# A change to a kernel

A Trainium2 kernel in raw Bass. Each change is traced through the code before it is run; then its result is given, and at the end why.

## The inputs

From the reference program:

~~~python
D_MODEL = 1024
BATCH = 1
SEQ = 512
DEPTH = 2
BLOCK = 128
RET_HEADS = 4
RET_DIM = 128
SB_HEADS = 8
SB_DIM = 64
DIFF_HEADS = 8
DIFF_DIM = 64
REL_BUCKETS = 32
REL_MAX_DIST = 128
D_FF = 2816
CONV_W = 3
ALPHA = (2 * DEPTH) ** 0.25
BETA = (8 * DEPTH) ** -0.25
LN_EPS = 1e-5
ROPE_BASE = 10000.0
RET_W = RET_HEADS * RET_DIM
SB_W = SB_HEADS * SB_DIM
EVEN_IN = 4 * RET_W + 3 * SB_W
EVEN_SPLITS = [RET_W, 2 * RET_W, 3 * RET_W, 4 * RET_W, 4 * RET_W + SB_W, 4 * RET_W + 2 * SB_W]
DIFF_W = DIFF_HEADS * 2 * DIFF_DIM
ODD_IN = 3 * DIFF_W
N_EVEN = (DEPTH + 1) // 2
N_ODD = DEPTH // 2
DEPTH_2 = 1
MEM_LEN = 256
EPS = 1e-6
SSD_INNER = 2 * D_MODEL
SSD_HEAD_DIM = 64
SSD_HEADS = SSD_INNER // SSD_HEAD_DIM
SSD_GROUPS = 4
SSD_HPG = SSD_HEADS // SSD_GROUPS
SSD_STATE = 128
SSD_CONV = 5
SSD_CHUNK = 128
SSD_XBC = SSD_INNER + 2 * SSD_GROUPS * SSD_STATE
ATTN_HEAD_DIM = 64
ATTN_Q_HEADS = D_MODEL // ATTN_HEAD_DIM
ATTN_KV_HEADS = 4
ATTN_WINDOW = 128
ATTN_BLOCK = 128
def setup_inputs(seed=0):
    out = dict(first_inputs(seed))
    for name, value in second_inputs(seed + 1).items():
        if name != "x":
            out[name + "_2"] = value
    return out
def setup_inputs(seed=0):
    import zlib
    import numpy as np
    out = dict(_drawn_inputs(seed))
    spreads = {}
    factors = {'lam_q1': 8.0,
     'lam_q2': 2.918,
     'lam_k2': 4.496,
     'subln_g': 8.0,
     'conv_b': 4.76,
     'norm_mix_g_2': 3.53,
     'conv_b_2': 3.3,
     'ssd_norm_g_2': 5.574,
     'attn_sink_2': 64.0,
     'norm_xattn_g_2': 8.0,
     'norm_mem_g_2': 8.0,
     'norm_ffn_g_2': 4.266,
     'norm_final_g_2': 8.058,
     'd_skip_2': 8.0}
    for name, (base, spread) in spreads.items():
        noise = np.random.default_rng([zlib.crc32(name.encode()), seed]).standard_normal(out[name].shape)
        drawn = base * np.exp(spread * noise) if base else spread * noise
        out[name] = __import__('jax').numpy.asarray(drawn.astype(out[name].dtype))
    for name, factor in factors.items():
        out[name] = (out[name] * factor).astype(out[name].dtype)
    return out
~~~

## The kernel

This version passes the check below. Parts that the changes do not touch are left out, as marked.

~~~python
import math
from contextlib import ExitStack
import numpy as np
import concourse.bass as bass
from concourse import mybir
F32 = mybir.dt.float32
F32R = mybir.dt.float32r
ALU = mybir.AluOpType
ACT = mybir.ActivationFunctionType
AX_X = mybir.AxisListType.X
ds = bass.ds
P = 128
S = 512
CH = S // P
# ... lines 15 to 18 left out
RET_H, SB_H, DIFF_H = 4, 8, 8
MEM = 256
SSD_TILES, GROUPS = 16, 4
EPS_LN, EPS_RMS = 1e-5, 1e-6
ALPHA = 4 ** 0.25
LAM_INIT = 0.8 - 0.6 * math.exp(-0.3)
NEG = -1e30
RING = 4
BLK = 8
DOWN = (8, 8, 6)
STAGES = [
    ("even_in", 28, (8,)), ("even_out", 8, (8,)), ("up0", 44, (8,)), ("down0", 8, DOWN),
    ("odd_in", 24, (8,)), ("odd_out", 8, (8,)), ("up1", 44, (8,)), ("down1", 8, DOWN),
    ("bcdt", 9, (8,)), ("ssd", 32, (8,)), ("br_ssd", 16, None), ("qkv", 12, (8,)),
    ("br_attn", 16, (8,)), ("mix_out", 8, (8,)), ("xq", 8, (8,)), ("xkv", 16, (8,)),
    ("xout", 8, (8,)), ("ffn_in", 44, (8,)), ("ffn_out", 8, DOWN),
]
UNITS = {"br_ssd": 24}
UB, TB = {}, {}
_u = _t = 0
for _name, _tiles, _blocks in STAGES:
    UB[_name], TB[_name] = _u, _t
    _u += UNITS.get(_name, _tiles * len(_blocks or ()))
    _t += _tiles
N_UNITS = _u
PAR = {}
N_PAR = 0
for _name, _n in [
    ("ln1_g0", 8), ("ln1_b0", 8), ("ln2_g0", 8), ("ln2_b0", 8), ("ln1_g1", 8), ("ln1_b1", 8),
    ("ln2_g1", 8), ("ln2_b1", 8), ("cw0", 132), ("cb0", 44), ("cw1", 132), ("cb1", 44),
    ("subln", 1), ("lq1", 1), ("lk1", 1), ("lq2", 1), ("lk2", 1),
    ("mix_g", 8), ("xattn_g", 8), ("mem_g", 8), ("ffn_g", 8), ("final_g", 8), ("ssd_g", 16),
    ("cw2", 120), ("cb2", 24), ("dtb", 1), ("alog", 1), ("dskip", 16), ("sink", 16), ("eps", 2),
    ("relb", 8),
]:
    PAR[_name] = N_PAR
    N_PAR += _n
CONST = {}
N_CONST = 0
for _name, _n in [("ident", 128), ("ones", 128), ("tri", 128), ("past", 128), ("notpast", 128), ("negones", 128),
                  ("upto", 128), ("onward", 128)]:
    CONST[_name] = N_CONST
    N_CONST += _n
XH, XL = 0, 8
BIG = 16
# ... lines 64 to 69 stand in the diff
    def __getitem__(self, index):
        part, n, *rest = index
        first = n.start if isinstance(n, slice) else n
        for start, count, tensor in self.regions:
            if start <= first < start + count:
                n = slice(n.start - start, n.stop - start) if isinstance(n, slice) else n - start
                return tensor[(part, n, *rest)]
        raise IndexError(first)
    def at(self, first, offset, lo=0, hi=S):
        if isinstance(offset, int):
            return self[:, first + offset, lo:hi]
        start, _, tensor = next(r for r in self.regions if r[0] <= first < r[0] + r[1])
        return tensor[:, ds(offset + (first - start), 1), lo:hi].rearrange("p a n -> p (a n)")
class Units:
    def __init__(self, base, i=0, per=0):
        self.base, self.i, self.per = base, i, per
    def __add__(self, k):
        return Units(self.base + k, self.i, self.per)
    @property
    def slot(self):
        return self.base % RING
    @property
    def count(self):
        return self.i * self.per + self.base
    @property
    def in_slot(self):
        return self.i * (self.per // RING) + self.base // RING
class Tiles:
    def __init__(self, base, i=0, per=0):
        self.base, self.i, self.per = base, i, per
    def __add__(self, k):
        return Tiles(self.base + k, self.i, self.per)
    @property
    def bank(self):
        return self.base % 2
    @property
    def in_bank(self):
        return self.i * (self.per // 2) + self.base // 2
def ffn_stage_numbers(stage):
    return {"up0": 0, "down0": 0, "up1": 1, "down1": 1, "ffn_in": 2, "ffn_out": 2}[stage]
def build(nc, dram, out):
    ctx = ExitStack()
    with ctx:
        base = (nc.sbuf_base + 63) // 64 * 64
        ctx.enter_context(nc.sbuf_tensor("arena_room", [P, N_SLOTS * S + 16], F32))
        def place(name, first, n, dtype):
            return first, n, nc.alloc_sbuf_tensor_at(name, [P, n, S], dtype, offset=base + first * S * 4)
        A = Slots(place("big", BIG, RES - BIG, F32), place("res_tmp", RES, N_SLOTS - RES, F32))
        AR = Slots(place("x_split", XH, BIG, F32R), place("big_r", BIG, RES - BIG, F32R))
# ... lines 119 to 125 left out
        ps = ctx.enter_context(nc.psum_tensor("ps", [P, 6, S], F32))
# ... lines 127 to 132 left out
        def col(name, k=0):
            c = PAR[name] + k
            return par[:, ds(c, 1)] if not isinstance(c, int) else par[:, c:c + 1]
# ... lines 136 to 172 left out
            "w_wt": ("d_wt", 32),
            "x_wt": ("d_wt", 96),
            "w_recip": ("d_recip", 32),
            "x_recip": ("d_recip", 64),
            "w_z": ("d_coef", 32),
        }
        def ev(name):
            name = SHARED.get(name, (name, 0))[0]
            if name not in s:
                s[name] = sem(name)
            return s[name]
        def nth(name, n):
            return n + SHARED[name][1]
        def table_of_exp_and_ln(act):
            act.add_instruction(mybir.InstLoadActFuncSet(
                name=nc.get_next_instruction_name(), act_func_set_id=6, engine=mybir.EngineType.Activation))
        def repeat(eng, n, body, peel=0):
            if n - peel > 1:
                with eng.Fori(0, n - peel) as i:
                    body(i)
            else:
                for i in range(n - peel):
                    body(i)
            for i in range(n - peel, n):
                body(i)
        def load_unit(sp, u, wait=True):
            if wait:
                sp.wait_ge(lo_done, (u + (-RING)).count + 1)
            n = u.count
            src = dram["stream"][n] if isinstance(n, int) else dram["stream"][ds(n, 1)].rearrange("a p n -> p (a n)")
            sp.dma_start(w_raw[:, u.slot], src).then_inc(landed[u.slot], 16)
        def split_hi(act, u):
            if isinstance(u.count, int) and u.count >= N_UNITS:
                return
            act.wait_ge(landed[u.slot], 16 * (u.in_slot + 1))
            if u.base >= RING:
                act.wait_ge(units_used, (u + (-RING)).count + 1)
            act.activation(w_hi[:, u.slot], w_raw[:, u.slot], ACT.Copy).then_inc(hi_done, 1)
        def split_lo(dve, u):
            if isinstance(u.count, int) and u.count >= N_UNITS:
                return
            dve.wait_ge(hi_done, u.count + 1)
            dve.tensor_tensor(w_lo[:, u.slot], w_raw[:, u.slot], w_hi[:, u.slot].bitcast(F32),
                              ALU.subtract).then_inc(lo_done, 1)
# ... lines 217 to 222 stand in the diff
                    if ready is not None:
# ... lines 224 to 232 stand in the diff
        def linear_pe(pe, stage, hi, lo, blocks=(8,), n=S, ready=None):
            tiles = dict((a, b) for a, b, _ in STAGES)[stage]
            def body(i, ready=None):
                for j in range(4):
                    product_tile(pe, Units(UB[stage] + j * len(blocks), i, 4 * len(blocks)),
                                 Tiles(TB[stage] + j, i, 4), hi, lo, blocks, n, None if j else ready)
            if ready is None:
                repeat(pe, tiles // 4, body)
            else:
                body(0, ready)
                with pe.Fori(1, tiles // 4) as i:
                    body(i)
        def tile_done(eng, u, units=1):
            eng.wait_ge(units_used, u.count + units)
        def evacuated(eng, t):
            eng.wait_ge(acc_free[t.bank], t.in_bank + 2)
        def stage_evacuated(eng, stage):
            tiles = dict((a, b) for a, b, _ in STAGES)[stage]
            for k in (2, 1):
                evacuated(eng, Tiles(TB[stage] + tiles - k))
        def ln_pe(pe, c, stage):
            pe.wait_ge(ev("tile_sum"), (KD - 1) * (c + 1))
            pe.matmul(ps[:, 0], ones, A[:, TILE_SUM], start=True, stop=False)
            evacuated(pe, Tiles(TB[stage] + KD - 1))
            pe.matmul(ps[:, 0], ones, A[:, RES + KD - 1], start=False, stop=True).then_inc(ev("ln_sum"), 1)
            for k in range(KD):
                pe.wait_ge(ev("ln_sq"), KD * c + k + 1)
                mm = pe.matmul(ps[:, 1], ones, A[:, TMP + k], start=(k == 0), stop=(k == KD - 1))
            mm.then_inc(ev("ln_var"), 1)
        TILE_SUM = TMP + 7
        def add_tile(dve, c, k, t):
            if k == KD - 1:
                return
            evacuated(dve, t)
            x, total = A[:, RES + k], A[:, TILE_SUM]
            if k == 0:
                dve.tensor_copy(total, x).then_inc(ev("tile_sum"), 1)
            else:
                dve.wait_ge(ev("tile_sum"), (KD - 1) * c + k)
                dve.tensor_tensor(total, total, x, ALU.add).then_inc(ev("tile_sum"), 1)
        def ln_act(act, c, g, b, split=True):
            table_of_exp_and_ln(act)
            for k in range(KD):
                act.wait_ge(ev("ln_centred"), KD * c + k + 1)
                act.activation(A[:, TMP + k], A[:, RES + k], ACT.Square).then_inc(ev("ln_sq"), 1)
            act.wait_ge(ev("ln_var"), c + 1)
            act.activation(ps[:, 1], ps[:, 1], ACT.Ln, bias=col("eps"), scale=1.0 / D).then_inc(ev("ln_log"), 1)
            act.wait_ge(ev("ln_log"), c + 1)
            act.activation(ps[:, 1], ps[:, 1], ACT.Exp, scale=-0.5).then_inc(ev("ln_rstd"), 1)
            for k in range(KD):
                act.wait_ge(ev("ln_scaled"), KD * c + k + 1)
                if split:
                    act.activation(AR[:, XH + k], A[:, RES + k], ACT.Identity, bias=col(b, k)).then_inc(ev("x_hi"), 1)
                else:
                    act.activation(A[:, RES + k], A[:, RES + k], ACT.Identity, bias=col(b, k)).then_inc(ev("ln_x"), 1)
                    act.wait_ge(ev("ln_x"), k + 1)
                    square(act, 0, RES, k)
        def ln_dve(dve, c, g, b, split=True):
            dve.wait_ge(ev("ln_sum"), c + 1)
            for k in range(KD):
                dve.scalar_tensor_tensor(A[:, RES + k], ps[:, 0], -1.0 / D, A[:, RES + k],
                                         ALU.mult, ALU.add).then_inc(ev("ln_centred"), 1)
            dve.wait_ge(ev("ln_rstd"), c + 1)
            for k in range(KD):
                dve.scalar_tensor_tensor(A[:, RES + k], A[:, RES + k], col(g, k), ps[:, 1], ALU.mult,
# ... lines 298 to 304 left out
        def x_lo(dve, count, k, b):
            dve.wait_ge(ev("x_hi"), count + KD + 1)
            dve.scalar_tensor_tensor(AR[:, XL + k], A[:, RES + k], col(b, k), AR[:, XH + k].bitcast(F32),
                                     ALU.add, ALU.subtract).then_inc(ev("x_lo"), 1)
# ... lines 309 to 318 left out
        def input_act(act):
            for k in range(KD):
                act.wait_ge(ev("x_t"), nth("x_t", k + 1))
                act.activation(AR[:, XH + k], ps[:, k % 6], ACT.Copy).then_inc(ev("x_hi"), 1)
        def input_dve(dve):
            for k in range(KD):
                dve.wait_ge(ev("x_hi"), k + 1)
                dve.tensor_tensor(AR[:, XL + k], ps[:, k % 6], AR[:, XH + k].bitcast(F32),
# ... lines 327 to 331 left out
        def even_in_act(act):
# ... lines 333 to 344 left out
            def rest(first, n, func, scale=1.0):
                def body(i):
                    for j in range(4):
# ... lines 348 to 350 left out
                        act.activation(A.at(BIG, 4 * i + (first + j)), acc[t.bank][:], func,
                                       scale=scale).then_inc(acc_free[t.bank], 1)
# ... lines 353 to 358 left out
        def even_in_dve(dve):
            dve.wait_ge(ev("tables_in"), 16)
            for n in range(8):
# ... lines 362 to 368 left out
                dve.tensor_tensor(y, y, x, ALU.add).then_inc(ev("rot_done"), 1)
# ... lines 370 to 393 left out
        def ret_scores_pe(pe, h):
# ... lines 395 to 399 left out
            for c in range(CH):
                mm = pe.matmul(packed(h)[:, OFF[c]:OFF[c] + LEN[c]], A[:, RK + h, c * P:(c + 1) * P],
                               A[:, RQ + h, c * P:S], start=(c < 3), stop=True, skip_group_check=True)
# ... lines 403 to 427 left out
        def ret_act(act):
            table_of_exp_and_ln(act)
            act.wait_ge(ev("bias_out"), 16)
            for pair in PAIRS:
# ... lines 432 to 443 left out
                for h in pair:
                    act.wait_ge(ev("ret_var"), h + 1)
                    act.activation(q(h), ps[:, 3 * (h % 2) + 1], ACT.Ln, bias=col("eps"),
                                   scale=1.0 / P).then_inc(ev("ret_log"), 1)
                for h in pair:
                    act.wait_ge(ev("ret_log"), h + 1)
                    act.activation(q(h), q(h), ACT.Exp, scale=-0.5).then_inc(ev("ret_rstd"), 1)
                for h in pair:
                    act.wait_ge(ev("ret_y"), h + 1)
                    act.activation(AR[:, YH + h], o(h), ACT.Copy).then_inc(ev("y_hi"), 1)
        def ret_dve(dve):
# ... lines 455 to 462 left out
            for pair in PAIRS:
                for h in pair:
                    weights(h)
                for h in pair:
                    o = A[:, TMP + 6 + h % 2]
                    dve.wait_ge(ev("ret_mean"), h + 1)
                    dve.scalar_tensor_tensor(o, ps[:, 3 * (h % 2)], -1.0 / P, o, ALU.mult,
                                             ALU.add).then_inc(ev("ret_d"), 1)
# ... lines 471 to 478 left out
                for h in pair:
                    dve.wait_ge(ev("y_hi"), h + 1)
                    dve.tensor_tensor(AR[:, YL + h], A[:, TMP + 6 + h % 2], AR[:, YH + h].bitcast(F32),
                                      ALU.subtract).then_inc(ev("y_lo"), 1)
        def sb_half(h):
            return slice(64 * (h % 2), 64 * (h % 2) + 64)
# ... lines 485 to 487 left out
        def sb_pe(pe):
            def scores(h):
# ... lines 490 to 494 left out
                for c in range(CH):
                    mm = pe.matmul(packed(h)[:, OFF[c]:OFF[c] + LEN[c]],
                                   A[r, SK + h // 2, c * P:(c + 1) * P], A[r, SQ + h // 2, c * P:S],
                                   start=(c < 3), stop=True, skip_group_check=True)
                mm.then_inc(ev("sb_z"), 1)
            def sums(h):
                pe.wait_ge(ev("sb_sp"), h + 1)
                for c in range(CH):
                    for e in range(c, CH):
                        n = LEN[e]
                        at = OFF[c] + LEN[c] - n
                        mm = pe.matmul(packed(h)[:, at:at + n], tri if e == c else negones,
                                       sb_work(h)[:, OFF[e]:OFF[e] + n], start=False, stop=True,
                                       skip_group_check=True)
                mm.then_inc(ev("sb_arg"), 1)
            def values(h):
# ... lines 511 to 517 left out
                for c in range(CH):
                    mm = pe.matmul(acc[h // 2 % 2][r, c * P:S],
                                   A[:, SV + h // 2, c * P + 64 * (h % 2):c * P + 64 * (h % 2) + 64],
                                   sb_work(h)[:, OFF[c]:OFF[c] + LEN[c]], start=(c == 0), stop=(c == 3),
                                   skip_group_check=True)
# ... lines 523 to 531 left out
        def sb_act(act):
            def softplus(h):
# ... lines 534 to 543 left out
                act.activation(w, w, ACT.Exp, scale=-1.0).then_inc(ev("sb_exp"), 1)
# ... lines 545 to 549 left out
            def result(t):
                act.wait_ge(ev("sb_o"), 2 * t + 2)
                act.activation(AR[:, YH + 4 + t], acc[t % 2][:], ACT.Copy).then_inc(ev("y_hi"), 1)
# ... lines 553 to 559 left out
        def sb_dve(dve):
            def softplus(h):
                w, z = sb_work(h), packed(h)
                dve.wait_ge(ev("sb_log"), h + 1)
                dve.scalar_tensor_tensor(w[:, 0:1280], z[:, 0:1280], 0.0, w[:, 0:1280], ALU.max,
                                         ALU.add).then_inc(ev("sb_softplus"), 1)
# ... lines 566 to 570 left out
            def mask(h):
                dve.wait_ge(ev("sb_arg"), h + 1)
                for c in range(CH):
                    d = packed(h)[:, OFF[c]:OFF[c] + P]
                    ins = dve.tensor_tensor(d, d, notpast, ALU.add)
                ins.then_inc(ev("sb_neg"), 1)
            def result(t):
                dve.wait_ge(ev("y_hi"), RET_H + t + 1)
                dve.tensor_tensor(AR[:, YL + 4 + t], acc[t % 2][:], AR[:, YH + 4 + t].bitcast(F32),
# ... lines 580 to 595 left out
        def residual_x(dve, n):
            dve.tensor_tensor(A.at(RES, n), AR.at(XH, n).bitcast(F32), AR.at(XL, n).bitcast(F32),
                              ALU.add).then_inc(ev("resid_x"), 1)
        def mixer_out_dve(dve, stage, c):
            for n in range(KD):
# ... lines 601 to 604 left out
                dve.scalar_tensor_tensor(A[:, RES + n], A[:, RES + n], ALPHA, acc[t.bank][:],
                                         ALU.mult, ALU.add).then_inc(acc_free[t.bank], 1)
# ... lines 607 to 613 left out
        def conv_up_act(act, stage):
            f = ffn_stage_numbers(stage)
            def body(i):
                for q in range(2):
                    up, gate, act_gate, prod = pair_work(q)
                    for m, x in ((0, up), (1, gate)):
# ... lines 620 to 623 left out
                        act.activation(x, acc[t.bank][:], ACT.Identity, bias=col(f"cb{f}", tile),
                                       scale=col(f"cw{f}", tile + 88)).then_inc(ev("conv_now"), 1)
# ... lines 626 to 630 left out
                    act.activation(AR.at(GH, 2 * i + q), prod, ACT.Copy).then_inc(ev("g_hi"), 1)
            repeat(act, 11, body)
        def conv_up_dve(dve, stage):
            f = ffn_stage_numbers(stage)
            def body(i):
                for q in range(2):
                    up, gate, act_gate, prod = pair_work(q)
                    for m, x in ((0, up), (1, gate)):
# ... lines 639 to 644 left out
                        dve.scalar_tensor_tensor(x[:, 1:S], a[:, 0:S - 1], col(f"cw{f}", tile + 44), x[:, 1:S],
                                                 ALU.mult, ALU.add).then_inc(ev("conv_tap1"), 1)
                        dve.wait_ge(ev("conv_tap1"), c + 1)
                        dve.scalar_tensor_tensor(x[:, 2:S], a[:, 0:S - 2], col(f"cw{f}", tile), x[:, 2:S],
                                                 ALU.mult, ALU.add).then_inc(acc_free[t.bank], 1)
# ... lines 650 to 656 left out
                    dve.tensor_tensor(AR.at(GL, 2 * i + q), prod, AR.at(GH, 2 * i + q).bitcast(F32),
# ... lines 658 to 673 left out
        def down_dve(dve, stage, c=None):
            for n in range(KD):
                u, t = Units(UB[stage] + 3 * n), Tiles(TB[stage] + n)
                x = A[:, RES + n]
                if c is not None:
# ... lines 679 to 682 left out
                if c is not None:
                    dve.wait_ge(ev("resid_x"), KD * c + n + 1)
                dve.scalar_tensor_tensor(x, x, ALPHA if c is not None else 1.0, acc[t.bank][:],
                                         ALU.mult, ALU.add).then_inc(acc_free[t.bank], 1)
                split_lo(dve, u + (RING + 2))
                if c is not None:
# ... lines 689 to 697 left out
        def bias_pe(pe):
            pe.wait_ge(ev("onehot_in"), 16)
            pe.wait_ge(ev("x_lo"), KD)
            for b in range(2):
                mm = pe.matmul(ps[0:8, b, 0:320], par[0:33, PAR["relb"]:PAR["relb"] + 8],
                               two_slots(ONEHOT, slice(0, 33))[:, 320 * b:320 * b + 320], start=True, stop=True)
# ... lines 704 to 706 left out
        def bias_act(act):
            act.wait_ge(ev("bias_row"), 1)
            act.activation(two_slots(BIAS_ROW, slice(0, 8)).rearrange("p (b n) -> p b n", b=2), ps[0:8, 0:2, 0:320],
# ... lines 710 to 712 left out
        def bias_dve(dve):
# ... lines 714 to 720 left out
            dve.tensor_scalar(NEG_LAM, small[:, 12:13], -LAM_INIT, None, ALU.add).then_inc(ev("lam"), 1)
# ... lines 722 to 725 left out
        def copy_tiles_act(act, stage, first, n, base, scale=1.0):
            def body(i):
                for j in range(4):
# ... lines 729 to 731 left out
                    act.activation(A.at(base, 4 * i + (first + j)), acc[t.bank][:], ACT.Copy,
                                   scale=scale).then_inc(acc_free[t.bank], 1)
# ... lines 734 to 764 left out
        def diff_pe(pe):
            def scores(it):
# ... lines 767 to 772 left out
                for p in range(2):
                    r = slice(64 * p, 64 * p + 64)
# ... lines 775 to 808 left out
        def diff_act(act):
            def softmax(it):
                nk = P * (it % CH + 1)
                for p in range(2):
                    x = d_soft(it, p)[:, 0:nk]
                    act.wait_ge(ev("d_max"), 2 * it + p + 1)
                    act.activation(x, x, ACT.Exp, bias=d_stat(it, 2 + p), scale=-1.0,
# ... lines 816 to 829 left out
            def rstd(h):
                q = A[:, DK + h]
                act.wait_ge(ev("d_sum"), h + 1)
                act.activation(q, acc[h % 2][:], ACT.Ln, bias=col("eps"), scale=1.0 / P).then_inc(ev("d_log"), 1)
                act.wait_ge(ev("d_log"), h + 1)
                act.activation(q, q, ACT.Exp, scale=-0.5).then_inc(ev("d_rstd"), 1)
            def y_hi(h):
                act.wait_ge(ev("d_y"), h + 1)
                act.activation(AR[:, DYH + h], A[:, DQ + h], ACT.Copy).then_inc(ev("y_hi"), 1)
# ... lines 839 to 850 left out
        def diff_dve(dve):
            def biased(it):
# ... lines 853 to 859 left out
                for p in range(2):
                    dve.tensor_tensor_reduce(d_soft(it, p)[:, 0:nk], d_scores(it, p)[:, 0:nk],
                                             A[:, DBIAS + h, S - nk:S], -1.0, 3e38, ALU.add, ALU.min,
                                             d_stat(it, 2 + p)).then_inc(ev("d_max"), 1)
            def combine(it):
# ... lines 865 to 873 left out
                dve.scalar_tensor_tensor(e0, e1, d_stat(it, 7), e0, ALU.mult, ALU.add).then_inc(ev("d_w"), 1)
            def y(h):
# ... lines 876 to 879 left out
                dve.tensor_scalar(o, o, col("subln"), 1.0 - LAM_INIT, ALU.mult, ALU.mult).then_inc(ev("d_y"), 1)
            def y_lo(h):
                dve.wait_ge(ev("y_hi"), 8 + h + 1)
                dve.tensor_tensor(AR[:, DYL + h], A[:, DQ + h], AR[:, DYH + h].bitcast(F32),
# ... lines 884 to 899 left out
        SQ_SUM = TMP + 7
# ... lines 901 to 904 left out
        def add_square(dve, c, k, n=S):
# ... lines 906 to 908 left out
            q, total = A[:, TMP + 4 + k % 2, 0:n], A[:, SQ_SUM, 0:n]
            if k == 0:
                dve.tensor_copy(total, q).then_inc(ev("sq_sum"), 1)
            else:
                dve.wait_ge(ev("sq_sum"), (KD - 1) * c + k)
                dve.tensor_tensor(total, total, q, ALU.add).then_inc(ev("sq_sum"), 1)
        def rms_act(act, c, hi=XH, n=S, split=True):
            table_of_exp_and_ln(act)
            act.wait_ge(ev("rms_sum"), nth("rms_sum", c + 1))
            act.activation(ps[:, 2, 0:n], ps[:, 2, 0:n], ACT.Ln, bias=col("eps", 1), scale=1.0 / D).then_inc(ev("rms_log"), 1)
            act.wait_ge(ev("rms_log"), nth("rms_log", c + 1))
            act.activation(ps[:, 2, 0:n], ps[:, 2, 0:n], ACT.Exp, scale=-0.5).then_inc(ev("rms_rstd"), 1)
            if split:
                for k in range(KD):
                    act.wait_ge(ev("rms_h"), KD * c + k + 1)
                    act.activation(AR[:, hi + k, 0:n], A[:, TMP + k, 0:n], ACT.Copy).then_inc(ev("h_hi"), 1)
        def rms_dve(dve, c, src, hi, lo, g, n=S, split=True):
            def low(k):
                dve.wait_ge(ev("h_hi"), nth("h_hi", KD * c + k + 1))
                dve.tensor_tensor(AR[:, lo + k, 0:n], A[:, TMP + k, 0:n], AR[:, hi + k, 0:n].bitcast(F32),
                                  ALU.subtract).then_inc(ev("h_lo"), 1)
            dve.wait_ge(ev("rms_rstd"), nth("rms_rstd", c + 1))
            for k in range(KD):
                dve.scalar_tensor_tensor(A[:, TMP + k, 0:n], A[:, src + k, 0:n], col(g, k), ps[:, 2, 0:n],
# ... lines 933 to 937 left out
        BT, CT, CB, TAB, ROWS, BG = 48, 52, 60, 65, 66, 31
        DT, DA, ONE_ROWS, R_DIAG = 56, 57, 58, 59
        XT, XTOK, VH, VL = 56, 58, 16, 32
# ... lines 941 to 947 left out
        def rows_buf(b):
            return A[:, ROWS + 5 * b:ROWS + 5 * b + 5].rearrange("p b n -> p (b n)")
        def part(b, c):
            return rows_buf(b)[:, BACK[c]:BACK[c] + S + P]
        cb_packed = A[:, CB:CB + 5].rearrange("p b n -> p (b n)")
        tab = A[:, TAB].rearrange("p (k c h) -> p k c h", k=2, c=CH)
# ... lines 954 to 966 left out
        def conv5_act(act, t, m, x):
            act.activation(x, acc[t.bank][:], ACT.Identity, bias=col("cb2", m),
                           scale=col("cw2", m + 48)).then_inc(ev("c5_now"), 1)
        def conv5_dve(dve, t, count, m, x):
            a = acc[t.bank]
            dve.wait_ge(ev("c5_now"), count + 1)
            for n, j in enumerate((0, 1, 3, 4)):
                d = j - 2
                o, i = (x[:, 0:S - d], a[:, d:S]) if d > 0 else (x[:, -d:S], a[:, 0:S + d])
                ins = dve.scalar_tensor_tensor(o, i, col("cw2", m + 24 * j), o, ALU.mult, ALU.add)
# ... lines 977 to 981 left out
        def bcdt_act(act):
            u, t = Units(UB["bcdt"]), Tiles(TB["bcdt"])
            tile_done(act, u)
            r = slice(0, 64)
# ... lines 986 to 990 left out
            act.activation(d, d, ACT.Exp, scale=-1.0).then_inc(ev("s_exp"), 1)
# ... lines 992 to 997 left out
            rows = rows_buf(0)
# ... lines 999 to 1018 left out
            for k in range(2):
                h, g = slice(32 * k, 32 * k + 32), slice(32 - 32 * k, 64 - 32 * k)
                act.activation(tab[:, 1, :, g], tab_t[:, 0, :, h], ACT.Copy).then_inc(ev("s_tab1"), 1)
        def bcdt_dve(dve):
            u, t = Units(UB["bcdt"]), Tiles(TB["bcdt"])
            r = slice(0, 64)
# ... lines 1025 to 1028 left out
            dve.tensor_scalar(e, a, par[r, PAR["dtb"]:PAR["dtb"] + 1], 0.0, ALU.add,
                              ALU.max).then_inc(acc_free[t.bank], 1)
            evacuated(dve, t)
            dve.tensor_tensor(d, d, e, ALU.add).then_inc(ev("s_dt"), 1)
# ... lines 1033 to 1038 left out
            rows = rows_buf(0)
            dve.wait_ge(ev("s_ones"), 1)
            for c in range(CH):
                dve.tensor_tensor_scan(rows[0:32, FORE[c]:FORE[c] + LEN[c]], A[0:32, ONE_ROWS, 0:LEN[c]],
                                       A[0:32, DA, c * P:S], 0.0, ALU.mult, ALU.add).then_inc(ev("s_rows"), 1)
                n = LENB[c]
                dve.tensor_tensor_scan(rows[32:64, BACK[c]:BACK[c] + n][:, ::-1], A[32:64, ONE_ROWS, 0:n],
                                       A[32:64, DA, 0:n][:, ::-1], 0.0, ALU.mult, ALU.add).then_inc(ev("s_rows"), 1)
# ... lines 1047 to 1055 left out
            for k in range(2):
                h, g = slice(32 * k, 32 * k + 32), slice(32 - 32 * k, 64 - 32 * k)
                dve.tensor_tensor(tab[:, 0, :, h], tab_t[:, 1, :, h], tab[:, 1, :, g],
                                  ALU.subtract).then_inc(ev("s_tab"), 1)
        def ssd_rows_dma(pool):
            rows = rows_buf(0)
            pool.wait_ge(ev("s_rows"), 8)
            for c in range(CH):
                for r, at, n in ((slice(0, 32), FORE[c], LEN[c]), (slice(32, 64), BACK[c], LENB[c])):
# ... lines 1065 to 1067 left out
            def body(i):
                for c in range(CH):
                    for b in range(2):
                        pool.wait_ge(ev("s_pv"), 8 * i + (2 * c + b + 1))
                        src = SCR_ROWS[ds(2 * i + b, 1), BACK[c]:BACK[c] + S + P].to_broadcast([P, S + P])
                        pool.dma_start(part(b, c), src).then_inc(ev(f"s_row_in{b}{c}"), 16)
            repeat(pool, SSD_TILES, body)
        CB_BANK = (3, 4, 5, 2)
        def ssd_pe(pe):
            def heads(f, j, first=False):
                pe.wait_ge(ev("s_xtok"), f + 1)
                if not first or j >= 2:
                    pe.wait_ge(ev("s_v0"), f + (-1))
                def x(b, c):
                    return A[:, XTOK + j % 2, c * P + 64 * b:c * P + 64 * b + 64]
                def o(b, lo, hi):
                    return ps[64 * b:64 * b + 64, j % 2, lo:hi]
                for c in range(CH):
                    pe.wait_ge(ev("s_w"), 8 * f + (2 * c + 3))
                    for b in range(2):
                        pe.matmul(o(b, c * P, S), x(b, c), rows_buf(b)[:, FORE[c]:FORE[c] + LEN[c]], start=(c == 0),
                                  stop=False, skip_group_check=True)
                    for b in range(2):
                        pe.matmul(o(b, 0, LENB[c]), x(b, c), rows_buf(b)[:, BACK[c]:BACK[c] + LENB[c]],
                                  start=False, stop=(c == 3), skip_group_check=True).then_inc(ev("s_pv"), 1)
# ... lines 1093 to 1107 left out
            def group(g, first=False):
                for j in range(4):
# ... lines 1110 to 1116 left out
                        heads(4 * g + (j - 1), (j - 1) % 4, first)
                    pe.wait_ge(ev("s_xt"), 4 * g + j + 1)
                    if j == 0:
                        pe.wait_ge(ev("s_cb_rest"), 4 * g + 4)
                    for c in range(CH):
                        mm = pe.transpose(ps[:, 2, c * P:(c + 1) * P], A[:, XT + j % 2, c * P:(c + 1) * P], ident)
                    mm.then_inc(ev("s_xtt"), 1)
            group(0, True)
            with pe.Fori(1, GROUPS) as g:
                group(g)
            heads(SSD_TILES - 1, 3)
            square_sum(GROUPS - 1)
        def ssd_act(act):
            act.wait_ge(ev("s_bc"), 2 * CH)
            def squares(g):
                for k in range(4):
                    act.wait_ge(ev("s_v"), 4 * g + (k + 1))
                    act.activation(A.at(VH, 4 * g + k), A.at(VL, 4 * g + k), ACT.Square).then_inc(ev("s_vsq"), 1)
            def rstd(g):
                act.wait_ge(ev("s_vsum"), g + 1)
                act.activation(ps[:, 5], ps[:, 5], ACT.Ln, bias=col("eps", 1), scale=1.0 / S).then_inc(ev("s_vlog"), 1)
                act.wait_ge(ev("s_vlog"), g + 1)
                act.activation(ps[:, 5], ps[:, 5], ACT.Exp, scale=-0.5).then_inc(ev("s_vrstd"), 1)
            def highs(g):
                for k in range(4):
                    act.wait_ge(ev("s_bc"), 2 * CH)
                    act.wait_ge(ev("s_vn"), 4 * g + (k + 1))
                    act.activation(AR.at(VH, 4 * g + k), A.at(VL, 4 * g + k), ACT.Copy).then_inc(ev("s_vhi"), 1)
            def table_rest(g):
                for c in range(CH):
                    act.wait_ge(ev("s_cb"), 4 * g + c + 1)
                    t = ps[:, CB_BANK[c]]
                    if c < 3:
                        ins = act.activation(cb_packed[:, FORE[c] + P:FORE[c] + LEN[c]], t[:, (c + 1) * P:S], ACT.Copy)
                    if c > 0:
                        ins = act.activation(cb_packed[:, BACK[c]:BACK[c] + c * P], t[:, 0:c * P], ACT.Copy)
                    ins.then_inc(ev("s_cb_rest"), 1)
            def group(g, first=False):
                for j in range(4):
                    f = 4 * g + j
                    uz, tz = Units(UB["ssd"] + 2 * j, g, 8), Tiles(TB["ssd"] + 2 * j, g, 8)
                    if j == 1 and not first:
                        squares(g + (-1))
                    if j == 2:
                        act.activation(A[:, BG], A.at(BT, g + 1), ACT.Copy).then_inc(ev("s_bg"), 1)
                    tile_done(act, uz + 1)
                    x = A[:, XT + j % 2]
                    conv5_act(act, tz + 1, 8 + f, x)
                    act.activation(A.at(VH, f), acc[tz.bank][:], ACT.Silu).then_inc(acc_free[tz.bank], 1)
                    split_hi(act, uz + RING)
                    split_hi(act, uz + 1 + RING)
                    if j == 0:
# ... lines 1169 to 1176 stand in the diff
                    act.activation(A[:, XTOK + j % 2], ps[:, 2], ACT.Copy).then_inc(ev("s_xtok"), 1)
                    table_of_exp_and_ln(act)
                    if j == 1 and not first:
                        rstd(g + (-1))
# ... lines 1181 to 1187 stand in the diff
                                ins = act.activation(x, x, ACT.Exp, bias=tab[:, 0, c, ds(head, 1)])
                            ins.then_inc(ev("s_e"), 1)
            act.activation(A[:, BG], A[:, BT], ACT.Copy).then_inc(ev("s_bg"), 1)
            group(0, True)
            with act.Fori(1, GROUPS) as g:
                group(g)
            squares(GROUPS - 1)
            rstd(GROUPS - 1)
            highs(GROUPS - 1)
        def ssd_dve(dve):
# ... lines 1198 to 1213 stand in the diff
                dve.wait_ge(ev("s_skip"), f + 1)
                dve.tensor_tensor(v, v, ps[:, j % 2], ALU.add).then_inc(ev("s_v0"), 1)
                dve.wait_ge(ev("s_v0"), f + 1)
                dve.tensor_tensor(v, v, A.at(VH, f), ALU.mult).then_inc(ev("s_v"), 1)
            def scaled(g):
                dve.wait_ge(ev("s_vrstd"), g + 1)
                for k in range(4):
                    v = A.at(VL, 4 * g + k)
                    dve.scalar_tensor_tensor(v, v, col("ssd_g", 4 * g + k), ps[:, 5], ALU.mult,
                                             ALU.mult).then_inc(ev("s_vn"), 1)
            def lows(g):
                for k in range(4):
                    f = 4 * g + k
                    dve.wait_ge(ev("s_vhi"), f + 1)
                    dve.tensor_tensor(AR.at(VL, f), A.at(VL, f), AR.at(VH, f).bitcast(F32),
                                      ALU.subtract).then_inc(ev("s_vlo"), 1)
            def table_diagonals(g):
                dve.wait_ge(ev("s_w"), 32 * g + 1)
                for c in range(CH):
                    dve.wait_ge(ev("s_cbt"), 4 * g + c + 1)
                    t = ps[:, CB_BANK[c], c * P:(c + 1) * P]
                    at = BACK[c] + c * P
                    dve.tensor_tensor(cb_packed[:, FORE[c]:FORE[c] + P], t, upto, ALU.mult)
                    dve.tensor_tensor(cb_packed[:, at:at + P], t, onward, ALU.mult).then_inc(ev("s_cb"), 1)
            def group(g, first=False):
                for j in range(4):
                    f = 4 * g + j
                    uz, tz = Units(UB["ssd"] + 2 * j, g, 8), Tiles(TB["ssd"] + 2 * j, g, 8)
                    x = A[:, XT + j % 2]
                    conv5_dve(dve, tz + 1, f + 8, f + 8, x)
                    if j == 0:
                        table_diagonals(g)
                    split_lo(dve, uz + RING)
                    split_lo(dve, uz + 1 + RING)
                    if j == 2 and not first:
                        scaled(g + (-1))
                    if j or not first:
                        out(4 * g + (j - 1), (j - 1) % 4)
                    if j == 0:
                        dve.wait_ge(ev("s_cb"), 4 * g + 4)
# ... lines 1254 to 1266 stand in the diff
            out(SSD_TILES - 1, 3)
            scaled(GROUPS - 1)
            lows(GROUPS - 1)
        MIX = 48
        def br_ssd_pe(pe):
            gated_pe(pe, "br_ssd", VH, VL, (8, 8), ("s_vlo", 0))
        def gated_pe(pe, stage, hi, lo, blocks, ready):
            per = 1 + len(blocks)
            for j in range(KD):
                u, t = Units(UB[stage] + per * j), Tiles(TB[stage] + 2 * j)
                product_tile(pe, u, t, XH, XL)
                product_tile(pe, u + 1, t + 1, hi, lo, blocks, ready=None if j else ready)
        def gated_act(act, stage, first, blocks):
            if not first:
                act.wait_ge(ev("s_pv"), 2 * CH * (SSD_TILES + 1))
            per = 1 + len(blocks)
            def body(i):
                for j in range(4):
                    u, t = Units(UB[stage] + per * j, i, 4 * per), Tiles(TB[stage] + 2 * j, i, 8)
                    tile_done(act, u)
                    if 4 * i + j >= 2:
                        evacuated(act, t + (-3))
                        if first:
                            act.wait_ge(ev("mixed"), 4 * i + j - 1)
                    act.activation(A[:, TMP + j % 2], acc[t.bank][:], ACT.Sigmoid).then_inc(acc_free[t.bank], 1)
                    split_hi(act, u + RING)
                    for m in range(1, per):
                        split_hi(act, u + (m + RING))
            for i in range(2):
                body(i)
        def gated_dve(dve, stage, first, blocks):
            per = 1 + len(blocks)
            def body(i):
                for j in range(4):
                    u, t = Units(UB[stage] + per * j, i, 4 * per), Tiles(TB[stage] + 2 * j, i, 8)
                    n = 8 * first + 4 * i + j
                    m = A.at(MIX, 4 * i + j)
                    for k in range(per - 1):
                        split_lo(dve, u + (k + RING))
                    evacuated(dve, t)
                    tile_done(dve, u + 1, len(blocks))
                    g = A[:, TMP + j % 2]
                    if first:
                        dve.tensor_tensor(g, g, acc[(t + 1).bank][:], ALU.mult).then_inc(acc_free[(t + 1).bank], 1)
                        evacuated(dve, t + 1)
                        dve.tensor_tensor(m, m, g, ALU.add).then_inc(ev("mixed"), 1)
# ... lines 1313 to 1342 left out
        def qkv_dve(dve):
            dve.wait_ge(ev("tables_in"), 32)
            for n in range(10):
# ... lines 1346 to 1351 left out
                dve.tensor_tensor(y, y, x, ALU.add).then_inc(ev("q_rot"), 1)
# ... lines 1353 to 1380 left out
        def win_pe(pe):
            stage_evacuated(pe, "qkv")
            transpose_pe(pe, (WV, WV + 1), CH, "wv_t", "wv_tok")
            def scores(it):
# ... lines 1385 to 1391 left out
                for b in range(2):
                    r = slice(64 * b, 64 * b + 64)
# ... lines 1394 to 1405 left out
            def values(f, c):
# ... lines 1407 to 1409 left out
                for b in range(2):
                    lo, hi = P * max(0, c - 1), P * min(CH, c + 2)
                    v = A[:, WV + f // 4, c * P + 64 * b:c * P + 64 * b + 64]
                    mm = pe.matmul(acc[f % 2][64 * b:64 * b + 64, lo:hi], v, A[:, w_turned(f, b) + c, lo:hi],
                                   start=(c == 0), stop=(c == 3), skip_group_check=True)
# ... lines 1415 to 1425 left out
        def win_act(act):
            transpose_act(act, (WV, WV + 1), CH, "wv_t", "wv_tok")
            table_of_exp_and_ln(act)
            def softmax(it):
                n = P * win_keys(it % CH)[1]
                act.wait_ge(ev("w_neg"), 2 * it + 2)
                for b in range(2):
                    x = w_soft(it, b)[:, 0:n]
                    act.activation(x, x, ACT.Exp, bias=w_stat(it, 2 + b), scale=-1.0,
# ... lines 1435 to 1448 left out
            def result(f):
                act.wait_ge(ev("w_o"), nth("w_o", f + 1))
                act.activation(AR[:, WOH + f], acc[f % 2][:], ACT.Copy).then_inc(ev("wo_hi"), 1)
# ... lines 1452 to 1459 left out
        def win_dve(dve):
            dve.tensor_scalar(NEG_SINK, par[:, PAR["sink"]:PAR["sink"] + 16], -1.0, None, ALU.mult).then_inc(ev("w_neg"), 1)
            dve.wait_ge(ev("w_neg"), 1)
            def masked(it):
# ... lines 1464 to 1469 left out
                for b in range(2):
                    dve.tensor_tensor_reduce(w_soft(it, b)[:, 0:n * P], ps[:, 2 * (it % 2) + b, 0:n * P],
                                             A[:, BAND, at:at + n * P], -0.125, 3e38, ALU.add, ALU.min,
# ... lines 1473 to 1478 left out
                dve.tensor_tensor(w_stat(it, 0, 2), s2, w_stat(it, 2, 2), ALU.add).then_inc(ev("w_neg"), 1)
            def combine(it):
                n = P * win_keys(it % CH)[1]
                dve.wait_ge(ev("w_exp"), 3 * (it + 1))
                dve.tensor_tensor(w_stat(it, 4, 2), w_stat(it, 4, 2), w_stat(it, 6, 2), ALU.add).then_inc(ev("w_z"), 1)
# ... lines 1484 to 1489 left out
            def result(f):
                dve.wait_ge(ev("wo_hi"), nth("wo_hi", f + 1))
                dve.tensor_tensor(AR[:, WOL + f], acc[f % 2][:], AR[:, WOH + f].bitcast(F32),
# ... lines 1493 to 1506 left out
        def mix_act(act):
            for k in range(KD):
                act.wait_ge(ev("mixed"), k + 1)
                act.activation(AR[:, MH + k], A[:, MIX + k], ACT.Copy).then_inc(ev("m_hi"), 1)
            residual_act(act, "mix_out", 1)
        def mix_dve(dve):
            for k in range(KD):
                dve.wait_ge(ev("m_hi"), nth("m_hi", k + 1))
                dve.tensor_tensor(AR[:, ML + k], A[:, MIX + k], AR[:, MH + k].bitcast(F32),
# ... lines 1516 to 1523 left out
        def residual_dve(dve, stage, c):
            for n in range(KD):
# ... lines 1526 to 1528 left out
                dve.tensor_tensor(x, x, acc[t.bank][:], ALU.add).then_inc(acc_free[t.bank], 1)
# ... lines 1530 to 1615 left out
        def xattn_act(act):
# ... lines 1617 to 1633 left out
            def result(h, k):
                n = XD * h + k
                act.wait_ge(ev("x_o"), nth("x_o", n + 1))
                act.activation(AR[:, XOH + n], acc[k][:], ACT.Copy).then_inc(ev("xo_hi"), 1)
# ... lines 1638 to 1647 left out
        def xattn_dve(dve):
# ... lines 1649 to 1661 left out
            def result(h, k):
                n = XD * h + k
                dve.wait_ge(ev("xo_hi"), nth("xo_hi", n + 1))
                dve.tensor_tensor(AR[:, XOL + n], acc[k][:], AR[:, XOH + n].bitcast(F32),
# ... lines 1666 to 1681 left out
        def ffn_act(act):
            def body(i):
                for q in range(2):
# ... lines 1685 to 1691 left out
                    act.activation(AR.at(GH, 2 * i + q), prod, ACT.Copy).then_inc(ev("g_hi"), 1)
            repeat(act, 11, body)
        def ffn_dve(dve):
            def body(i):
                for q in range(2):
# ... lines 1697 to 1707 left out
                    dve.tensor_tensor(AR.at(GL, 2 * i + q), prod, AR.at(GH, 2 * i + q).bitcast(F32),
# ... lines 1709 to 1791 left out
        def _(pool):
            pool.dma_start(two_slots(ONEHOT, slice(0, 33)), dram["onehot"]).then_inc(ev("onehot_in"), 16)
# ... lines 1794 to 1796 left out
            row = two_slots(BIAS_ROW, slice(0, 8))
# ... lines 1798 to 1834 left out
def unit_stack(w, blocks):
    k, n = w.shape
    t = w.reshape(k // P, P, n // P, P).transpose(2, 1, 0, 3)
    parts, at = [], 0
    for m in blocks:
        part = np.zeros((n // P, P, BLK, P), w.dtype)
        part[:, :, :m] = t[:, :, at:at + m]
        parts.append(part)
        at += m
    return np.stack(parts, 1).reshape(-1, P, BLK * P)
# ... lines 1845 to 1853 left out
def stream_arrays(x):
    parts = [
# ... lines 1856 to 1861 left out
    at = np.cumsum([0, 2048, 2048, 1024, 64, 1024, 256, 256, 1024, 1024]).tolist()
# ... lines 1863 to 1867 left out
    parts += [
# ... lines 1869 to 1877 left out
    return parts
def par_array(x):
# ... lines 1880 to 1882 left out
    for l in range(2):
# ... lines 1884 to 1886 left out
        put(f"cb{l}", columns(pairs(x["conv_b"][l])))
# ... lines 1888 to 1901 left out
    put("dskip", columns(np.repeat(x["d_skip_2"][0], 64)))
# ... lines 1903 to 1970 left out
~~~

## The check

Each version is built for the chip and then run in the instruction-level simulator with its race detector on. The run must end, and the outputs must be finite and agree with the reference within bounds. A version can fail by a data race, a semaphore race, a deadlock, NaN or inf, wrong values, a read of memory that it has not written, or a refusal by the build. The simulator fills memory that was never written with NaN and refuses most reads of bytes that still belong to an earlier tile. The race detector takes semaphore waits and drains, with what follows from them, as order. Queue order serves between TensorE's matmuls and transposes, except in the row-tile case below; on another engine it does not order a compute instruction's write after an earlier compute instruction's read, whatever the distance. It also counts as data races, when nothing orders them, two engines on one PSUM bank and 32-partition quadrant, reads included; two matmuls from different row tiles of one tiling mode into one bank and quadrant; and two Pool instructions in which different Q7 cores both read or both write the same 16 partitions, the cores being counted from each operand's start partition. A wait on an engine's compute instruction covers its earlier compute instructions. Most reads of SBUF or PSUM bytes last written under another tensor's name are refused, padding included.

## Change 1, to the kernel above

~~~diff
--- before.py
+++ after.py
@@ -64,6 +64,7 @@
 RES = 60
 TMP = 68
 N_SLOTS = 76
+HALF = 256
 class Slots:
     def __init__(self, *regions):
         self.regions = regions
@@ -217,6 +218,7 @@
         def product_tile(pe, u, t, hi, lo, blocks=(8,), n=S, ready=None):
             pe.wait_ge(acc_free[t.bank], t.in_bank + 1)
             a, k, total = acc[t.bank], 0, sum(blocks)
+            parts = [slice(at, at + HALF) for at in range(0, n, HALF)]
             for m in blocks:
                 pe.wait_ge(lo_done, u.count + 1)
                 for b in range(m):
@@ -224,9 +226,10 @@
                         pe.wait_ge(ev(ready[0]), ready[1] + k + 1)
                     wh = w_hi[:, u.slot, b * P:(b + 1) * P]
                     wl = w_lo[:, u.slot, b * P:(b + 1) * P]
-                    pe.matmul(a[:, 0:n], wh, AR[:, hi + k, 0:n], start=(k == 0), stop=False)
-                    pe.matmul(a[:, 0:n], wh, AR[:, lo + k, 0:n], start=False, stop=False)
-                    mm = pe.matmul(a[:, 0:n], wl, AR[:, hi + k, 0:n], start=False, stop=(k == total - 1))
+                    for w, x in ((wh, hi), (wh, lo), (wl, hi)):
+                        for h in parts:
+                            mm = pe.matmul(a[:, h], w, AR[:, x + k, h], start=(k == 0 and w is wh and x == hi and h.start == 0),
+                                           stop=(k == total - 1 and w is wl), skip_group_check=True)
                     k += 1
                 mm.then_inc(units_used, 1)
                 u = u + 1
@@ -1169,8 +1172,6 @@
                         table_rest(g)
                     evacuated(act, tz + 1)
                     act.activation(x, x, ACT.Silu).then_inc(ev("s_xt"), 1)
-                    act.wait_ge(ev("s_xt"), f + 1)
-                    act.activation(A.at(VL, f), x, ACT.Copy, scale=col("dskip", f)).then_inc(ev("s_skip"), 1)
                     if j == 3 and not first:
                         highs(g + (-1))
                     act.wait_ge(ev("s_xtt"), f + 1)
@@ -1181,7 +1182,7 @@
                     for c in range(CH):
                         for b in range(2):
                             w = rows_buf(b)
-                            act.wait_ge(ev("s_cap"), 8 * f + (2 * c + b + 1))
+                            act.wait_ge(ev(f"s_row_in{b}{c}"), 16 * (f + 1))
                             for k, at, n in ((0, FORE[c], LEN[c]), (1, BACK[c], LENB[c])):
                                 head = g * 8 + (2 * j + b + 32 * k)
                                 x = w[:, at:at + n]
@@ -1198,16 +1199,10 @@
             dve.wait_ge(ev("s_tab"), 2)
             dve.memset(small[:, 41:42], 0.0).then_inc(ev("s_pv"), 2 * CH)
             dve.memset(small[:, 42:43], 0.0).then_inc(ev("s_w"), 1)
-            def cap(f, head, b, c):
-                dve.wait_ge(ev(f"s_row_in{b}{c}"), 16 * (f + 1))
-                x = rows_buf(b)[:, (S + 2 * P) * c:(S + 2 * P) * c + 2 * P].rearrange("p (k n) -> p k n", k=2)
-                own = tab[:, 1, c].rearrange("p (k h) -> p k h", k=2)
-                own = own[:, :, ds(head, 1)].to_broadcast([P, 2, P])
-                dve.tensor_tensor(x, x, own, ALU.min).then_inc(ev("s_cap"), 1)
             def times_cb(f, b, c):
                 dve.wait_ge(ev("s_e"), 8 * f + (2 * c + b + 1))
                 w, cb = part(b, c), cb_packed[:, BACK[c]:BACK[c] + S + P]
-                dve.tensor_tensor(w, w, cb, ALU.mult).then_inc(ev("s_w"), 1)
+                dve.scalar_tensor_tensor(w, w, 3e38, cb, ALU.min, ALU.mult).then_inc(ev("s_w"), 1)
             def out(f, j):
                 v = A.at(VL, f)
                 dve.wait_ge(ev("s_pv"), 8 * f + 4 * CH)
@@ -1254,13 +1249,11 @@
                         dve.wait_ge(ev("s_cb_rest"), 4 * g + 4)
                     if j == 3 and not first:
                         lows(g + (-1))
-                    parts = [(b, c) for c in range(CH) for b in range(2)]
-                    for n in range(len(parts) + 2):
-                        if n < len(parts):
-                            b, c = parts[n]
-                            cap(f, g * 8 + (2 * j + b), b, c)
-                        if n >= 2:
-                            times_cb(f, *parts[n - 2])
+                    dve.wait_ge(ev("s_xt"), f + 1)
+                    dve.tensor_scalar(A.at(VL, f), x, col("dskip", f), None, ALU.mult).then_inc(ev("s_skip"), 1)
+                    for c in range(CH):
+                        for b in range(2):
+                            times_cb(f, b, c)
             group(0, True)
             with dve.Fori(1, GROUPS) as g:
                 group(g)
~~~

### Trace

1. The hunks, in order:
   - `HALF = 256` is a new module constant.
   - `product_tile` splits each product over `acc[t.bank]` into column halves, with new start/stop flags and `skip_group_check`.
   - `ssd_act` loses the wait on `s_xt` and the `dskip` copy into VL.
   - The exps in `ssd_act` wait on `s_row_in{b}{c}` instead of `s_cap`.
   - `ssd_dve` loses `cap`, and `times_cb` becomes min 3e38, then multiply.
   - The `ssd_dve` group gains a wait on `s_xt` and a `tensor_scalar` into VL with `s_skip`. The eight `times_cb` calls then run without interleaved caps.

2. `product_tile`, shapes. For n=512, `parts` is [0:256] and [256:512]. For n=256 it is one slice. The printed default is S, and `MEM = 256` also divides evenly. The locals `w`, `x` and `h` hide nothing used later in the function.

3. Does the second half accumulate onto an old tile? At k=0 the first matmul is (wh, hi, 0:256) with start=True. The Trainium skill's PSUM page says this clears the written bits of the whole 2 KiB bank on the quadrants written. The weights have 128 columns, so all four quadrants are cleared. The matmul for 256:512 has start=False, finds clear bits and overwrites. The (wh, lo) and (wl, hi) matmuls then add in both halves. At k=1 no start occurs, because `k == 0` is false. With two blocks (`br_ssd`, total 16), k runs on to 15 and there is still only one start. The reverse choice, start on both halves, would have cleared the first half's bits before its next add. This code avoids that.

4. Stop and increment. At k=total-1 both halves of wl have stop=True. `mm` is the last half, so each block increments `units_used` once as before. Matmuls complete in program order, so both halves are complete at that count. `w is wh` compares the same object put in the tuple, so it holds for the first two entries.

5. Removed ACT copy, new DVE `tensor_scalar`. Who wrote x before the read? ACT's Silu increments `s_xt`, and DVE does `dve.wait_ge(ev("s_xt"), f + 1)`. The counts are 1 for f=0, 7 for f=6 and 16 for f=15, one increment per f. The read goes through `A[:, XT + j % 2]`, the name Silu wrote. The operand `col("dskip", f)` is a [P,1] scalar, and `col` accepts a loop expression, as in `scaled`. Both tensors are fp32 in SBUF. The value x·dskip is unchanged.

6. Can ACT overwrite x while DVE still reads it? Slot 56+j%2 is rewritten by `conv5_act` at f+2. At f+1 ACT does `evacuated(act, tz + 1)` before its Silu. That count comes from `conv5_dve` of f+1, which follows the `tensor_scalar` of f on DVE, and a wait on an engine's compute instruction covers its earlier compute instructions. For f=0 the rewrite is at f=2 and the covering wait at f=1. Across the group edge, f=3 is covered by f=4's wait before f=5's write. PE's transposes are covered by ACT's `s_xtt` wait.

7. Is VL(f) free for DVE to write? Earlier PE or ACT users of slots 32 to 47 were ordered before ACT's old write by what ACT had waited for. ACT's old write followed only `s_xt` of the same f. DVE now waits for exactly that instruction, so it inherits all that order. `lows(g-1)` writes tiles four to seven places lower, other bytes.

8. `out(f)` used to wait for ACT's `s_skip`, which also covered ACT's write of `A.at(VH, f)`. Now `s_skip` comes from DVE itself. Is VH still ordered? On ACT the VH Silu precedes the x Silu that carries `s_xt`, and DVE waited for `s_xt` at f+1 before reaching `out(f)`. It closes. DVE's own write and read of VL still have `dve.wait_ge(ev("s_skip"), f + 1)` between them. The skill's VectorE page says that the DRAIN after each op does not make a same-engine read-after-write safe, and the check takes such a wait as order.

9. The exp's new wait. Pool's DMA (i=f, b, c) increments `s_row_in{b}{c}` by 16, so trip f ends at 16(f+1), the value ACT waits for: 16, 112, 256 at f=0, 6, 15. Can a later DMA fill the count? The DMA of f+1 waits for `s_pv` at 8(f+1)+(2c+b+1). That comes from `heads(f)`, after `s_w`, after `times_cb`, after ACT's `s_e` for the same part. So only one DMA per semaphore is in flight and no semaphore race follows.

10. What else did ACT get from `s_cap`? First, `tab[:, 0]`, written by DVE before `s_tab`. ACT's `evacuated(act, tz + 1)` at f=0 waits for a DVE instruction after `ssd_dve`'s `s_tab` wait, so it covers the table. Second, XTOK: the copy at f must follow `heads(f-2)`. The `s_xtt` wait at f covers PE through `heads(f-1)`. Third, row bytes from earlier phases: Pool waits for `s_pv`, first raised by the memset after `s_tab`, before any row DMA.

11. DVE no longer waits for the rows. `times_cb` waits for `s_e` at 8f+(2c+b+1), and both exps of that part precede the increment on ACT, which itself waited for the DMA. `s_w` still rises by one per part, from the initial 1, matching PE's 8f+2c+3 and `table_diagonals`' 32g+1.

12. Deadlock? For f: DVE conv5, ACT Silu (`s_xt`), PE transpose, ACT XTOK and exps, DVE `times_cb`, PE `heads(f)`. DVE's new wait needs only the Silu, which needs `conv5_dve`, already issued. At j=3, `lows(g-1)` needs `highs(g-1)`, which sits after Silu on ACT and needs `s_vn` from `scaled` at j=2. No cycle closes. In the first group these calls are skipped.

13. Values without the cap. The cap touched [768c, 768c+256). BACK and FORE differ by LENB, so this is the last backward block and the first forward block: the two diagonal ones. In the allowed triangle the row value is at most the own value, so the cap did nothing there. In the other triangle the exponent can be large and positive and may overflow to +inf. Then min(inf, 3e38)=3e38, and cb there is t·`upto` or t·`onward`, exactly 0, so the product is 0. Off-diagonal blocks were never capped. The order min then mult is the right one, as inf·0 would be NaN.

14. Does an intermediate inf itself fail? The exp output may hold +inf in SBUF until `times_cb`. PE reads only after `s_w`, so no inf enters a sum. The stated requirement is finite outputs. Any guard on intermediates is not visible, and this stays the main residual risk. `scalar_tensor_tensor` reads two SBUF tensors that both start at partition 0, so it is legal.

15. Weighing. No certain fault was found. The riskiest new access is the uncapped exp, whose overflow is closed by `scalar_tensor_tensor(w, w, 3e38, cb, ALU.min, ALU.mult)`. The next is DVE's read of x, closed by `evacuated(act, tz + 1)` one tile later. The forecast is a pass, with inf on the way as the likeliest alternative.

Verdict before the run: it passes the check (chance of passing: 80 in 100).

### Result

The version produced NaN or inf.

~~~text
NonfiniteError: dt.float32@res_tmp_50_set+3200:[[8192, 128], [1, 512]]_acted has 6098 nonfinite elements, 9.3048095703125%
~~~

## Trying a fix

Steps 13 and 14 named it. Offset 3200 in `res_tmp` is slot 66 (`ROWS`) plus 128; the 512-wide output is likely part (0,0)'s forward exp, holding 6098 nonfinite elements before `times_cb` clamps. Removing `cap` caused this; ACT has no clamp, so the arguments need bounding before the exp.

~~~diff
--- before.py
+++ after.py
@@ -1183,5 +1183,5 @@
                         for b in range(2):
                             w = rows_buf(b)
-                            act.wait_ge(ev(f"s_row_in{b}{c}"), 16 * (f + 1))
+                            act.wait_ge(ev("s_cap"), 8 * f + (2 * c + b + 1))
                             for k, at, n in ((0, FORE[c], LEN[c]), (1, BACK[c], LENB[c])):
                                 head = g * 8 + (2 * j + b + 32 * k)
@@ -1200,4 +1200,10 @@
             dve.memset(small[:, 41:42], 0.0).then_inc(ev("s_pv"), 2 * CH)
             dve.memset(small[:, 42:43], 0.0).then_inc(ev("s_w"), 1)
+            def cap(f, head, b, c):
+                dve.wait_ge(ev(f"s_row_in{b}{c}"), 16 * (f + 1))
+                x = rows_buf(b)[:, (S + 2 * P) * c:(S + 2 * P) * c + 2 * P].rearrange("p (k n) -> p k n", k=2)
+                own = tab[:, 1, c].rearrange("p (k h) -> p k h", k=2)
+                own = own[:, :, ds(head, 1)].to_broadcast([P, 2, P])
+                dve.tensor_tensor(x, x, own, ALU.min).then_inc(ev("s_cap"), 1)
             def times_cb(f, b, c):
                 dve.wait_ge(ev("s_e"), 8 * f + (2 * c + b + 1))
@@ -1252,7 +1258,11 @@
                     dve.wait_ge(ev("s_xt"), f + 1)
                     dve.tensor_scalar(A.at(VL, f), x, col("dskip", f), None, ALU.mult).then_inc(ev("s_skip"), 1)
-                    for c in range(CH):
-                        for b in range(2):
-                            times_cb(f, b, c)
+                    parts = [(b, c) for c in range(CH) for b in range(2)]
+                    for n in range(len(parts) + 2):
+                        if n < len(parts):
+                            b, c = parts[n]
+                            cap(f, g * 8 + (2 * j + b), b, c)
+                        if n >= 2:
+                            times_cb(f, *parts[n - 2])
             group(0, True)
             with dve.Fori(1, GROUPS) as g:
~~~

With `cap` back between the row DMA and both exps, every diagonal exponent is bounded by the row's own value, so no exp overflows. `s_cap` rises eight times per f, as ACT expects, and the new `s_xt` wait needs only ACT work issued before those exps, so no cycle forms. The split products and the DVE skip product stay. A fault in either, hidden by the early stop, is the remaining risk, and it looks small. Chance of passing: 88 in 100.

The patched version passed the check.

The run confirms that capping before the exps cures the fault; it was not run on a chip. The patch takes back one part of the change, the removal of `cap`, and the 3e38 clamp stays as a spare. The split and the skip product are not proven singly.

Three sentences of the try need correcting. "ACT has no clamp" is too broad, since the Trainium skill's ScalarE page lists `Relu`, which clamps on one side. `cap` bounds the row entry by the own value, and the exponent is that entry plus the bias from `tab[:, 0]`. The `s_xt` wait does not need only ACT work, since that Silu also waits for `conv5_dve`. The definition of `FORE` is left out, so that the output is the forward part of (0,0) is inferred from the offset, the width of 512 and the columns that `cap` touches.

## Why change 1 failed

The deciding rule comes from the message, whose name ends in `_acted`, and the check's plain "NaN or inf" is consistent with it: an activation's nonfinite output fails the run even if a later instruction masks it. Before the change, `cap` and ACT's wait on `s_cap` protected the exps.

On a chip (not run), the min with 3e38 and a zero from `upto` or `onward` would give zero if the overflowed exp is +inf or large. Likely only the checker objects.

The trace in hindsight. Step 14 went wrong. It wrote "The exp output may hold +inf in SBUF until `times_cb`", then relied on finite final outputs and called any guard on intermediates not visible. The check lists "NaN or inf" among the failures without limiting it to the outputs, so the step had no ground for counting an inf on the way as acceptable.

What was never weighed is whether overflow really occurs. The passing kernel spent a DVE pass per part on `dve.tensor_tensor(x, x, own, ALU.min)` before the exp, and the new line carries a 3e38 clamp that has a purpose only if the exp overflows. Both point to real overflow. Step 15 named the uncapped exp as the riskiest access, but wrongly called its overflow closed by the min that comes after it, and forecast a pass.

The column arithmetic of step 13 holds, and the patched version caps those same columns again.

To carry over. When a clamp moves from before an exp to after it, ask whether the exp's own output can overflow on masked elements. Under a check that rejects inf on the way, a later min and a zero mask do not help.
